# A change to a kernel

A Trainium2 kernel in Tile for eight cores. Each change is traced through the code before it is run; then its result is given, and at the end why.

## The inputs

From the reference program:

~~~python
D_MODEL = 1024
BATCH = 1
SEQ = 512
DEPTH = 2
CHUNK = 64
N_MIXERS = 4
Q_BLOCK = 128
EPS = 1e-6
NEG_INF = -1e30
CONV_WIDTH = 3
MLA_HEADS = 16
MLA_Q_LORA = 256
MLA_KV_LORA = 256
MLA_NOPE = 64
MLA_ROPE = 32
MLA_V = 64
ROPE_THETA = 10000.0
GMLP_BLOCK = 128
GMLP_HALF = 2 * D_MODEL
GMLP_GROUPS = 8
GMLP_GC = GMLP_HALF // GMLP_GROUPS
SWA_WINDOW = 128
WIN_CHUNKS = SWA_WINDOW // CHUNK
WIN_KEYS = WIN_CHUNKS * CHUNK
SWA_Q_HEADS = 16
SWA_KV_HEADS = 4
SWA_GROUP = SWA_Q_HEADS // SWA_KV_HEADS
SWA_HD = 64
REL_BUCKETS = 32
REL_MAX_DIST = 128
FFN_HIDDEN = ((8 * D_MODEL + 3 * 256 - 1) // (3 * 256)) * 256
kernel_name = "hybrid_chunk_causal_interleaved_trunk"
_drawn_inputs = setup_float32
def setup_float32(seed: int = 0) -> dict:
    key = jax.random.key(0)
    ks = iter(jax.random.split(key, 40))
    f32 = jnp.float32
    def w(shape, fan_in):
        return jax.random.normal(next(ks), shape, f32) * fan_in ** -0.5
    def gain(shape):
        return 1.0 + 0.05 * jax.random.normal(next(ks), shape, f32)
    na, nb, ncm, nd = (n_layers_of(m) for m in range(N_MIXERS))
    d = D_MODEL
    return {
        "x": jax.random.normal(next(ks), (BATCH, SEQ, d), f32),
        "norm_mix_g": gain((DEPTH, d)),
        "norm_ffn_g": gain((DEPTH, d)),
        "ffn_w_gate": w((DEPTH, d, FFN_HIDDEN), d),
        "ffn_w_up": w((DEPTH, d, FFN_HIDDEN), d),
        "ffn_w_down": w((DEPTH, FFN_HIDDEN, d), FFN_HIDDEN),
        "final_norm_g": gain((d,)),
        "rel_bias": 0.5 * jax.random.normal(next(ks), (REL_BUCKETS, SWA_Q_HEADS), f32),
        "conv_w_in": w((na, d, 3 * d), d),
        "conv_w": w((na, CONV_WIDTH, d), CONV_WIDTH),
        "conv_w_out": w((na, d, d), d),
        "mla_w_dq": w((nb, d, MLA_Q_LORA), d),
        "mla_q_norm_g": gain((nb, MLA_Q_LORA)),
        "mla_w_uq": w((nb, MLA_Q_LORA, MLA_HEADS * (MLA_NOPE + MLA_ROPE)), MLA_Q_LORA),
        "mla_w_dkv": w((nb, d, MLA_KV_LORA + MLA_ROPE), d),
        "mla_kv_norm_g": gain((nb, MLA_KV_LORA)),
        "mla_w_ukv": w((nb, MLA_KV_LORA, MLA_HEADS * (MLA_NOPE + MLA_V)), MLA_KV_LORA),
        "mla_w_o": w((nb, MLA_HEADS * MLA_V, d), MLA_HEADS * MLA_V),
        "gmlp_w_in": w((ncm, d, 2 * GMLP_HALF), d),
        "gmlp_ln_g": gain((ncm, GMLP_HALF)),
        "gmlp_ln_b": 0.02 * jax.random.normal(next(ks), (ncm, GMLP_HALF), f32),
        "gmlp_w_s": w((ncm, GMLP_GROUPS, GMLP_BLOCK, GMLP_BLOCK), GMLP_BLOCK),
        "gmlp_b_s": gain((ncm, GMLP_GROUPS, GMLP_BLOCK)),
        "gmlp_w_out": w((ncm, GMLP_HALF, d), GMLP_HALF),
        "swa_w_qkv": w((nd, d, (SWA_Q_HEADS + 2 * SWA_KV_HEADS) * SWA_HD), d),
        "swa_sinks": jax.random.normal(next(ks), (nd, SWA_Q_HEADS), f32),
        "swa_w_o": w((nd, SWA_Q_HEADS * SWA_HD, d), SWA_Q_HEADS * SWA_HD),
    }
def setup_float32(seed=0):
    import zlib
    import numpy as np
    out = dict(_drawn_inputs(seed))
    spreads = {}
    factors = {'mla_q_norm_g': 8.0, 'mla_kv_norm_g': 8.0}
    for name, (base, spread) in spreads.items():
        noise = np.random.default_rng([zlib.crc32(name.encode()), seed]).standard_normal(out[name].shape)
        drawn = base * np.exp(spread * noise) if base else spread * noise
        out[name] = __import__('jax').numpy.asarray(drawn.astype(out[name].dtype))
    for name, factor in factors.items():
        out[name] = (out[name] * factor).astype(out[name].dtype)
    return out
def setup_inputs():
    return {k: jnp.asarray(v).astype(jnp.bfloat16) for k, v in setup_float32(0).items()}
~~~

## The kernel

This version passes the check below. Parts that the changes do not touch are left out, as marked.

~~~python
import numpy as np
import concourse.bass as bass
import concourse.tile as tile
from concourse import mybir
_BF = mybir.dt.bfloat16
_F32 = mybir.dt.float32
_FR = mybir.dt.float32r
_FH = mybir.dt.float16
_ALU = mybir.AluOpType
_AF = mybir.ActivationFunctionType
_AX = mybir.AxisListType
_ALL = ("core_a", "core_b", "hbm")
_G = [list(range(8))]
_EPS = 1e-6
_NS = 2
def input_shard_spec() -> dict[str, tuple]:
    return {
        "ffn_w_gate": (None, None, _ALL),
        "ffn_w_up": (None, None, _ALL),
        "ffn_w_down": (None, _ALL, None),
        "conv_w": (None, None, _ALL),
        "conv_w_out": (None, _ALL, None),
        "mla_w_uq": (None, None, _ALL),
        "mla_w_ukv": (None, None, _ALL),
    }
def _rope_np():
    inv = 10000.0 ** (-np.arange(0, 32, 2, dtype=np.float32) / np.float32(32))
    ang = np.arange(512, dtype=np.float32)[:, None] * inv[None, :].astype(np.float32)
    c, s = np.cos(ang).T, np.sin(ang).T
    return np.concatenate([c, c, c, c, -s, s, -s, s], 0).astype(np.float32)
def _pe(mms, cols):
    return mms * max(cols * 0.00052, 0.018)
def _act(cols):
    return 0.15 + cols * 0.00066
def _dve(cols):
    return 0.07 + cols * 0.00104
_LAT = {"PE": 0.2, "A": 0.17, "D": 0.13, "N": 0.0}
class _Merge:
    def __init__(self, warm):
        self.free = {"PE": 5.4, "Q": 7.6}
        self.now = 0.0
        self.done = {}
        self.warm = warm
    def _start(self, t):
        h = t[4]
        if h[0] == "join":
            return max(t[3], self.done[h[1]]) if h[1] in self.done else None
        if h[0] == "T":
            return max(t[3], h[1])
        rdy = t[2] if len(h) > 2 and h[2] else t[3]
        return rdy if h[0] == "N" else max(rdy, self.free.get(h[0], 0.0))
    def load(self, us):
        self.free["Q"] = max(self.free["Q"], self.now + 0.6) + us
        return self.free["Q"] + 0.25
    def _bulk(self, t):
        return t[5] or len(t[4]) > 3
    def run(self, threads):
        live = []
        for i, g in enumerate(threads):
            self._advance(live, [g, i, 0.0, 0.0, None, False], 0.0)
        while live:
            c = [(st + (0.0 if self._bulk(t) else 0.0), self._bulk(t), t[1], i) for i, t in enumerate(live) for st in [self._start(t)] if st is not None]
            t = live.pop(min(c)[3])
            h = t[4]
            start = self._start(t)
            if h[0] in ("join", "T"):
                t[2] = t[3] = start
            else:
                par = len(h) > 2 and h[2]
                rdy = t[2] if par else t[3]
                end = start + h[1]
                if h[0] == "PE":
                    k = int((start - self.free.get("PE", 0.0) - 0.2) / 0.068)
                    if k > 0:
                        self.warm(k)
                if h[0] != "N":
                    self.free[h[0]] = end
                end += _LAT[h[0]]
                t[2] = rdy
                t[3] = max(t[3], end) if par else end
            self.now = t[3]
            self._advance(live, t, t[3])
    def _advance(self, live, t, now):
        while True:
# ... lines 85 to 93 left out
            else:
                t[4] = h
                live.append(t)
                return
def kernel(tc: tile.TileContext, ins: dict, outs: list) -> None:
    nc = tc.nc
    out = outs[0]
    n = 512 // _NS
    no = n // 8
    nj = n // 128
    JT = [(0, 128), (128, 128), (256, 96)]
    ident_d = nc.inline_tensor(np.eye(128, dtype=np.float32), name="ident_c")
    rope_d = nc.inline_tensor(_rope_np(), name="rope_c")
    sb = tc.sbuf_pool(name="sb", bufs=1)
    psp = tc.psum_pool(name="ps", bufs=7)
    tmp = tc.sbuf_pool(name="tmp", bufs=2)
    with sb as sb, psp as psp, tmp as tmp, tc.manual_schedule():
        def T(name, shape, dt=_BF, tag=None):
            return sb.tile(shape, dt, name=name, tag=tag or name)
        def W(name, shape, dt=_BF, bufs=2, tag=None):
            return tmp.tile(shape, dt, name=name, tag=tag or name, bufs=bufs)
        def PS(shape, dt=_F32, name="ps"):
            return psp.tile(shape, dt, name=name, tag="ps")
        nc.scalar.preload_act_table_set("natural_log_exp_and_others")
        x = ins["x"]
        x_own = T("x_own", [128, 1024])
        pid = nc.sync.partition_id()
        for s in range(_NS):
            nc.sync.dma_start(x_own[no * s:no * s + no, :], x[0, bass.ds(pid * no + s * n, no), :])
        ident_f = T("ident_f", [128, 128], _F32)
        nc.scalar.dma_start(ident_f[:], ident_d[:, :])
        gv = T("gv", [47, 128])
        nc.scalar.dma_start(gv[0:16, :], ins["norm_mix_g"].rearrange("l (k p) -> (l k) p", p=128))
        w_in = T("w_in", [128, 8, 3, 128])
        win_v = ins["conv_w_in"][0].rearrange("(k p) (g m) -> p k g m", p=128, g=3)
        for g in (1, 2, 0):
            nc.sync.dma_start(w_in[:, :, g, :], win_v[:, :, g, bass.ds(pid * 128, 128)])
        nc.sync.dma_start(gv[16:32, :], ins["norm_ffn_g"].rearrange("l (k p) -> (l k) p", p=128))
        nc.sync.dma_start(gv[32:40, :], ins["final_norm_g"].rearrange("(k p) -> k p", p=128))
        nc.sync.dma_start(gv[40:42, :], ins["mla_q_norm_g"].rearrange("l (k p) -> (l k) p", p=128))
        nc.sync.dma_start(gv[42:44, :], ins["mla_kv_norm_g"].rearrange("l (k p) -> (l k) p", p=128))
        nc.sync.dma_start(gv[44:47, :], ins["conv_w"][0, :, :])
        w_co = T("w_co", [128, 1, 1024])
        nc.gpsimd.memset(x_own[no * _NS:128, :], 0.0)
        pw = psp.tile([128, 512], _F32, name="pw", tag="pw", bufs=1)
        def warm(k):
            for _ in range(k):
                nc.tensor.matmul(pw[:, 0:128], junk[:], junk[:], start=True, stop=True)
        sched = _Merge(warm)
        junk = T("junk", [128, 128])
# ... lines 144 to 154 left out
        mhi = T("mhi", [128, 128], _FR)
        mneginf = T("mneginf", [128, 64], _FR)
# ... lines 157 to 170 left out
        ident = T("ident", [128, 128])
# ... lines 172 to 174 left out
        kT = [T(f"kT{h}", [97, 512], _FR) for h in range(2)]
        for h in range(2):
            nc.gpsimd.tensor_copy(kT[h][96:97, :], ident_f[96:97, 96:97].to_broadcast([1, 512]))
        gT = T("gT", [128, 47], _F32)
        def gcol(i, k, m):
            return gT[:, i:i + k].unsqueeze(2).to_broadcast([128, k, m])
        wg = [T(f"wg{l}", [128, 8, 352]) for l in range(2)]
        wu = [T(f"wu{l}", [128, 8, 352]) for l in range(2)]
        wd = [T(f"wd{l}", [128, 3, 1024]) for l in range(2)]
        w_dc = T("w_dc", [128, 8, 640])
        nc.gpsimd.memset(w_dc[:, :, 576:640], 0.0)
        w_uq = T("w_uq", [128, 2, 192])
        w_ukv = T("w_ukv", [128, 2, 256])
        rope = T("rope", [128, 512], _F32)
        lnm = [T(f"lnm{s}", [128, no], _F32) for s in range(_NS)]
        grb = [T(f"grb{s}", [128, 8, no], _F32) for s in range(_NS)]
        rope_own = [T(f"rope_own{s}", [64, no], _F32) for s in range(_NS)]
        w_qa = T("w_qa", [128, 2, 128])
        w_qb = T("w_qb", [128, 2, 128])
        w_kn = T("w_kn", [128, 2, 128])
        w_v = T("w_v", [128, 2, 128])
        w_o = T("w_o", [128, 8, 1024])
        def after(dst, src):
            nc.gpsimd.tensor_copy(dst, src)
        def load(t, view, src, us):
            if src is not None:
                after(t[0:1, 0, 0:1], src)
            nc.sync.dma_start(t, view)
            sched.load(us)
        def ld_g(l, src):
            load(wg[l][:], ins["ffn_w_gate"][l].rearrange("(k p) m -> p k m", p=128), src, 2.15)
        def ld_u(l, src):
            load(wu[l][:], ins["ffn_w_up"][l].rearrange("(k p) m -> p k m", p=128), src, 2.15)
        def ld_d(l, src):
            load(wd[l][:, 0:2, :], ins["ffn_w_down"][l, 0:256, :].rearrange("(j p) m -> p j m", p=128), src, 2.15)
            nc.sync.dma_start(wd[l][0:96, 2, :], ins["ffn_w_down"][l, 256:352, :])
        def ld_o(q, src):
            load(w_o[:, 4 * q:4 * q + 4, :], ins["mla_w_o"][0].rearrange("(k p) m -> p k m", p=128)[:, 4 * q:4 * q + 4, :], src, 3.15)
        def ld_up():
            load(w_uq[:], ins["mla_w_uq"][0].rearrange("(k p) m -> p k m", p=128), None, 0.55)
            load(w_ukv[:], ins["mla_w_ukv"][0].rearrange("(k p) m -> p k m", p=128), None, 0.37)
            nc.sync.dma_start(rope[:], rope_d[:, :])
            for s in range(_NS):
                for i in range(2):
                    nc.sync.dma_start(rope_own[s][32 * i:32 * i + 32, :],
                                      rope_d[64 * i:64 * i + 32, bass.ds(pid * no + s * n, no)])
            sched.load(0.9)
        def ld_dq(src):
            load(w_dc[:, :, 0:256], ins["mla_w_dq"][0].rearrange("(k p) m -> p k m", p=128), src, 1.6)
        def ld_dkv(src):
            load(w_dc[:, :, 256:544], ins["mla_w_dkv"][0].rearrange("(k p) m -> p k m", p=128), src, 1.8)
        def t_prep():
            yield "N", 5.0
            yield "D", 0.3
            nc.vector.tensor_copy(w_dc[:, :, 544:560], w_dc[:, :, 528:544])
            nc.vector.tensor_copy(w_dc[:, :, 560:576], w_dc[:, :, 512:528])
            q4 = w_uq[:].rearrange("p a (h c) -> p a h c", h=2)
            kv4 = w_ukv[:].rearrange("p a (h c) -> p a h c", h=2)
            def hv(t, o, w):
                return t[:, :, o:o + 2 * w].rearrange("p a (h c) -> p a h c", h=2)
            yield "D", 0.3
            nc.vector.tensor_copy(hv(w_kn, 0, 64), kv4[:, :, :, 0:64])
            nc.vector.tensor_copy(hv(w_v, 0, 64), kv4[:, :, :, 64:128])
            yield "D", 0.3
            nc.vector.tensor_copy(hv(w_qb, 0, 32), q4[:, :, :, 64:96])
            nc.vector.tensor_copy(hv(w_qb, 64, 32)[:, :, :, 0:16], q4[:, :, :, 80:96])
            yield "D", 0.3
            nc.vector.tensor_copy(hv(w_qb, 64, 32)[:, :, :, 16:32], q4[:, :, :, 64:80])
            nc.vector.tensor_copy(hv(w_qa, 0, 64), q4[:, :, :, 0:64])
            return "prep"
        hG = [[T(f"hG{s}{i}", [128, 8, 4 * no], _FH) for i in range(2)] for s in range(_NS)]
        yA = [[T(f"yA{s}{i}", [128, 8, 4 * no]) for i in range(2)] for s in range(_NS)]
        cG = [T(f"cG{s}", [128, 8, 5 * no], _FH) for s in range(_NS)]
        oA = [T(f"oA{s}", [128, 8, no]) for s in range(_NS)]
        bufs = [*hG[0], *hG[1], *yA[0], *yA[1], *cG, *oA]
        qT = [T(f"qT{h}", [97, 512], _FR) for h in range(2)]
        with tc.collective(replica_groups=_G, shared_outs=[b[:] for b in bufs], sems=16 * _NS) as cc:
            sems = list(cc.sems)
            def gather(dst, src, us, pat="R p f -> S p R f", **sizes):
                sem = sems.pop()
                kw = dict(sizes=sizes) if sizes else {}
                inc = cc.remote_dma_broadcast_einops(dst, src, remote_sem=sem, repeat=pat, **kw)
                return sem, inc, dst, sched.load(us)
            def a2a(dst, src, us):
                sem = sems.pop()
                inc = cc.remote_dma_broadcast_einops(dst, src, remote_sem=sem, rearrange="R p (S t) -> S p R t")
                return sem, inc, dst, sched.load(us)
            def land(t):
                cc.wait_inc(t[0], t[1], acquire=[t[2]])
            def rsqrt(dst, src, p=128):
                nc.scalar.activation(dst, src, _AF.Ln, bias=eps[0:p, :])
                nc.scalar.activation(dst, dst, _AF.Exp, scale=-0.5)
            def gather_h(s, emit):
                exs = []
                for i in range(2):
                    yield "D", _dve(n // 2)
                    h = W(f"h{i}", [128, 4, no], _FH)
                    emit(h, i)
                    exs.append(gather(hG[s][i][:], h[:].rearrange("p k t -> p (k t)"), 0.73))
                return h, exs
            def hview(s, k):
                return hG[s][k // 4][:].rearrange("p r (k t) -> p r k t", k=4)[:, :, k % 4, :]
            def down(s, key, w, srcs, ch, dt):
                exs = []
                for i in range(2):
                    y = W(f"y{i}", [128, 8, 4, no], dt)
                    yv = y[:].rearrange("p r k t -> p k r t")
                    def evac(i, yv, q, c, p, e):
                        yield e, (_dve if e == "D" else _act)(c * n)
                        if e == "D":
                            nc.vector.tensor_copy(yv[:, q:q + c], p[:])
                        else:
                            nc.scalar.activation(yv[:, q:q + c], p[:], _AF.Copy)
                        return key + (i, q)
                    pieces = ((0, 2, "A"), (2, 1, "D"), (3, 1, "A")) if i else ((0, 2, "A"), (2, 2, "D"))
                    for q, c, e in pieces:
                        for b in range(c):
                            yield "PE", _pe(len(srcs), n), q + b + i > 0, "bulk"
                            if b == 0:
                                p = PS([128, c, 8, no])
                            m = 4 * i + q + b
                            for j, (o, r) in enumerate(ch):
                                nc.tensor.matmul(p[:, b, :, :], w[0:r, j, 128 * m:128 * m + 128], srcs[j][0:r, :],
                                                 start=j == 0, stop=j == len(ch) - 1)
                        yield "fork", evac(i, yv, q, c, p, e)
                    if i == 0:
                        y0, p0 = y, pieces
                        yield "fork", send(s, key, y0, p0, 0, exs)
                yield from send(s, key, y, pieces, 1, exs)
                yield "join", key + ("sent", 0)
                return y, exs
            def send(s, key, y, pieces, i, exs):
                for q, _, _ in pieces:
                    yield "join", key + (i, q)
                dst = yA[s][i][:]
                if y.dtype != _BF:
                    dst = dst.bitcast(y.dtype)
                exs.insert(i, a2a(dst, y[:].rearrange("p r k t -> p (r k t)"), 0.73))
                return key + ("sent", i)
            def reduce(s, p, exs, ide, dt):
                for i in range(2):
                    yield "T", exs[i][3]
                    yield "PE", _pe(8, n // 2)
                    land(exs[i])
                    src = yA[s][i][:]
                    if dt != _BF:
                        src = src.bitcast(dt)
                    for r in range(8):
                        nc.tensor.matmul(p[:, 4 * i:4 * i + 4, :], ide[:], src[:, r, :], start=False, stop=i == 1 and r == 7)
            h0x = {}
            def keep(xr, p):
                yield "D", _dve(n)
                nc.vector.tensor_copy(xr[:], p[:])
                return ("x", xr.name)
            def stream(s):
                t0 = s * n
                if s == 0:
                    p0 = no * _NS
                    yield "T", 3.7
                    yield "A", 0.6
                    sq = W("sq0", [128, 512], tag="row", bufs=1)
                    ms = W("ms0", [128, 2], _F32)
                    nc.scalar.activation(sq[0:p0, :], x_own[0:p0, 0:512], _AF.Square, scale=1.0 / 32, accum_out=ms[0:p0, 0:1])
                    yield "D", 0.6, True
                    sq1 = W("sq1", [128, 512], tag="row1", bufs=1)
# ... lines 340 to 354 left out
                    for k in range(8):
                        nc.tensor.transpose(pt[:, k, :], xn[0:p0, 128 * k:128 * k + 128], ident_h[0:p0, 0:p0])
                    yield "D", 0.1, True
                    nc.vector.tensor_copy(gT[:, 0:16], pg[:])
                    for i in range(_NS):
                        def emit(h, b):
                            nc.vector.tensor_tensor(h[:], pt[:, 4 * b:4 * b + 4, no * i:no * i + no], gcol(4 * b, 4, no), op=_ALU.mult)
                        hx, h0x[i] = yield from gather_h(i, emit)
                        if i == 1:
                            load(w_co[:], ins["conv_w_out"][0].rearrange("p (k m) -> p k m", k=1), hx[0:1, 0, 0:1], 0.76)
                            ld_g(0, None)
                            ld_u(0, None)
                            ld_up()
                        yield "sig", ("h0", i)
                yield "join", ("h0", s)
                yield "T", h0x[s][1][3]
                ps3 = []
                for g in (1, 2, 0):
                    yield "PE", _pe(8, n)
                    if g == 1:
                        land(h0x[s][0])
                        land(h0x[s][1])
                    p = PS([128, n])
                    for k in range(8):
                        nc.tensor.matmul(p[:], w_in[:, k, g, :], hview(s, k), start=k == 0, stop=k == 7)
                    ps3.append(p)
                    if g == 1:
                        pc = p
# ... lines 383 to 409 left out
                if s == 0:
                    ld_d(0, y[0:1, 0, 0, 0:1])
                yield "PE", _pe(8, no)
                p = PS([128, 8, no])
                for m in range(8):
                    nc.tensor.matmul(p[:, m, :], x_own[:, 128 * m:128 * m + 128], ident[:, no * s:no * s + no], start=m == 0, stop=False)
                yield from reduce(s, p, exs, ident_h, _FH)
                xr = T(f"x1_{s}", [128, 8, no], _FR)
                yield "fork", keep(xr, p), True
                def stats(src):
                    yield "A", _act(n)
                    sq = W("sq", [128, 8, no])
                    nc.scalar.activation(sq[:], src, _AF.Square)
                    yield "PE", _pe(8, no)
                    pm = PS([128, no])
                    for k in range(8):
                        nc.tensor.matmul(pm[:], ones_ms[:], sq[:, k, :], start=k == 0, stop=k == 7)
                    return pm
                def xgain(src, gi, xg):
                    yield "D", _dve(n)
                    nc.vector.tensor_tensor(xg[:], src, gcol(gi, 8, no), op=_ALU.mult)
                    return ("xg", s, gi)
                def ffn(l, gi, src):
# ... lines 433 to 437 left out
                    if l == 0:
                        nc.scalar.activation(lnm[s][:], pm[:], _AF.Ln, bias=eps[:])
                        nc.scalar.activation(rb[:, 0, :], lnm[s][:], _AF.Exp, scale=-0.5)
                    else:
                        rsqrt(rb[:, 0, :], pm[:])
                    yield "join", ("xg", s, gi)
                    def emit(h, i):
                        nc.vector.tensor_tensor(h[:], xg[:, 4 * i:4 * i + 4, :], rb[:].to_broadcast([128, 4, no]), op=_ALU.mult)
                    h, exs = yield from gather_h(s, emit)
                    if l == 0:
                        nc.gpsimd.tensor_tensor(grb[s][:], gcol(8, 8, no), rb[:].to_broadcast([128, 8, no]), op=_ALU.mult)
                    if l == 0:
                        if s == 0:
                            ld_dq(h[0:1, 0, 0:1])
                        else:
                            ld_dkv(h[0:1, 0, 0:1])
                            ld_o(0, h[0:1, 0, 0:1])
                            ld_o(1, h[0:1, 0, 0:1])
                            yield "fork", t_prep(), True
                    yield "T", exs[0][3]
                    pgs, pus, sgs = {}, {}, {}
                    def mm(wt, j):
# ... lines 460 to 487 left out
                    def act(j):
                        w = JT[j][1]
                        yield "D", _dve(n)
                        a = W("xu", [128, n], _F32)
                        nc.vector.tensor_tensor(a[0:w, :], pus[j][:], xss[j][0:w, :], op=_ALU.mult)
                        yield "join", ("sig", s, l, j)
                        yield "D", _dve(n)
                        hd = W("hd", [128, n], bufs=6)
                        nc.vector.tensor_tensor(hd[0:w, :], a[0:w, :], sgs[j][0:w, :], op=_ALU.mult)
                        hid[j] = hd
                        return ("hid", s, l, j)
                    first = True
                    for op, j in (("g", 0), ("g", 1), ("u", 0), ("g", 2), ("u", 1), ("u", 2)):
# ... lines 501 to 508 left out
                        else:
                            pus[j] = yield from mm(wu, j)
                            yield "fork", act(j), True
                    for j in range(3):
                        yield "join", ("hid", s, l, j)
                    y, exs = yield from down(s, ("y", s, l), wd[l], hid, JT, _BF)
                    if l == 0 and s == 0:
                        ld_g(1, y[0:1, 0, 0, 0:1])
                        ld_u(1, y[0:1, 0, 0, 0:1])
                    yield "join", ("x", xr.name)
                    yield "PE", _pe(1, n)
                    p = PS([128, 8, no])
                    nc.tensor.matmul(p[:], ident_r[:], xr[:], start=True, stop=False)
                    yield from reduce(s, p, exs, ident, _BF)
                    return p
# ... lines 524 to 580 left out
                nc.scalar.activation(rb[:], rb[:], _AF.Exp, scale=-0.5)
                yield "D", _dve(4 * no)
                nc.vector.tensor_tensor(c[:, 0:4, :].rearrange("p (b a) t -> p b a t", b=2),
                                        csg[:].rearrange("p (b a) t -> p b a t", b=2),
                                        rb[:].unsqueeze(2).to_broadcast([128, 2, 2, no]), op=_ALU.mult)
                ex = gather(cG[s][:], c[:].rearrange("p a t -> p (a t)"), 0.91)
                if s == 0:
                    ld_d(1, c[0:1, 0, 0:1])
                yield "T", ex[3]
                cv = cG[s][:].rearrange("p r (a t) -> p r a t", a=5)
                yield "PE", _pe(2, n)
                land(ex)
                pb = PS([128, n])
                for a in range(2):
# ... lines 595 to 602 left out
                def evac_q():
                    yield "D", 0.55
                    q0 = W("q0", [128, n], _F32, tag="f0")
                    nc.vector.tensor_tensor(q0[:], pb[:], rope[:, t0:t0 + n], op=_ALU.mult)
                    q1 = W("q1", [64, n], _F32, tag="f1")
                    nc.vector.tensor_copy(q1[:], q0[64:128, :])
                    for h in range(2):
                        yield "D", 0.5
                        nc.vector.tensor_copy(kT[h][64:96, t0:t0 + n].rearrange("p (r t) -> p r t", r=8), cv[64:96, :, 4, :])
                        nc.vector.tensor_tensor(qT[h][64:96, t0:t0 + n], q0[32 * h:32 * h + 32, :], q1[32 * h:32 * h + 32, :], op=_ALU.add)
                        yield "sig", ("qr", s, h)
                    return ("qr", s)
                def evac_k():
                    for h in range(2):
                        yield "A", 2 * _act(n) - 0.1
                        nc.scalar.activation(kT[h][0:64, t0:t0 + n], pk[64 * h:64 * h + 64, :], _AF.Copy)
                        nc.scalar.activation(qT[h][0:64, t0:t0 + n], pa[64 * h:64 * h + 64, :], _AF.Copy)
                        yield "sig", ("k", s, h)
                    return ("k", s)
                def vproj():
                    ckv = W("ckv", [128, 2, n], _FH)
                    yield "D", 0.25
                    nc.vector.tensor_copy(ckv[:].rearrange("p a (r t) -> p a r t", r=8), cv[:, :, 2:4, :].rearrange("p r a t -> p a r t"))
                    yield "PE", _pe(4, 128)
                    pv = PS([128, nj, 2, 64])
                    for i in range(nj):
                        for a in range(2):
                            nc.tensor.matmul(pv[:, i, :, :], ckv[:, a, 128 * i:128 * i + 128], w_v[:, a, :], start=a == 0, stop=a == 1)
                    yield "D", _dve(n)
                    nc.vector.tensor_copy(v1[:, t0 // 128:t0 // 128 + nj, :, 0:64], pv[:])
                    return ("v", s)
# ... lines 634 to 637 left out
                def head(h):
# ... lines 639 to 655 left out
                    for i in range(nj):
                        col = h * nj + i
                        nc.tensor.matmul(pm[:, 128 * i:128 * i + 128], mneg[:, col:col + 1].to_broadcast([128, 128]), ident[:], start=True, stop=True)
                    yield "D", _dve(n)
                    nc.vector.tensor_copy(qT[h][96:97, t0:t0 + n], pm[96:97, :])
                    pts = []
                    for kp in range(nk // 2):
                        pS = PS([128, 512])
                        at = 0
                        for kt in (2 * kp, 2 * kp + 1):
                            qs = max(t0, 128 * kt)
                            w = t0 + n - qs
                            diag = 128 * kt >= t0
                            yield "PE", _pe(1, w + 64 * diag), kt > 0
                            nc.tensor.matmul(pS[:, at:at + w], kT[h][:, 128 * kt:128 * kt + 128], qT[h][:, qs:t0 + n], start=True, stop=not diag)
                            if diag:
                                nc.tensor.matmul(pS[:, at:at + 64], mhi[:], mneginf[:], start=False, stop=True)
                            pts.append((kp, at - (qs - t0)))
                            at += w
                        yield "A", _act(at), kp > 0
                        pt = W("pT", [128, 512], bufs=4)
                        nc.scalar.activation(pt[:, 0:at], pS[:, 0:at], _AF.Exp, scale=sc)
                        pts[-2:] = [(pt, o) for _, o in pts[-2:]]
                    yield "join", ("v", 0)
                    yield "join", ("v", s)
                    yield "PE", 0.035 * nj * nk
                    po[h] = PS([128, nj, 65], name=f"po{h}")
                    for i in range(nj):
                        j = t0 // 128 + i
                        for kt in range(j + 1):
                            pt, o = pts[kt]
# ... lines 687 to 704 left out
                for i in range(nj):
                    nc.tensor.transpose(pT[:, 128 * i:128 * i + 128], ot[:, i, :, :].rearrange("p h c -> p (h c)"), ident[:])
                yield "A", _act(n)
                o = W("o", [128, n])
                nc.scalar.activation(o[:], pT[:], _AF.Copy)
                ex = a2a(oA[s][:], o[:], 0.18)
                yield "T", ex[3]
                yield "join", ("x", xr.name)
                for m in range(8):
                    if m % 2 == 0:
# ... lines 715 to 735 left out
                rs = W("rs", [no, 1], _F32)
                rsqrt(rs[:], pm[:], no)
                def fin(i):
                    return hG[s][i][:].rearrange("p r f -> p (r f)").bitcast(_BF).rearrange("p (s f) -> p s f", s=nj)
                fx = {}
                def store(i, pt):
                    f = W(f"fo{i}", [no, 512], bufs=1)
                    if i == 0:
                        yield "D", _dve(512)
                        nc.vector.tensor_scalar(f[:], pt[:].rearrange("t k p -> t (k p)"), rs[:], None, op0=_ALU.mult)
                    else:
                        yield "A", _act(512)
                        nc.scalar.activation(f[:], pt[:].rearrange("t k p -> t (k p)"), _AF.Copy, scale=rs[:])
                    fx[i] = gather(fin(i), f[:], 0.73, "R (p s) f -> S (R p) s f", s=nj)
                    return ("f", s, i)
                for i in range(2):
                    yield "PE", 0.5, True
                    pt = PS([no, 4, 128])
                    for k in range(4):
                        nc.tensor.transpose(pt[:, k, :], xg[:, 4 * i + k, :], ident_f[:])
                    yield "fork", store(i, pt)
                for i in range(2):
                    yield "join", ("f", s, i)
                    yield "T", fx[i][3]
                    land(fx[i])
                    nc.sync.dma_start(out[0, s * n:s * n + n, 512 * i:512 * i + 512].rearrange("(q s) f -> q s f", s=nj), fin(i))
            sched.run([stream(s) for s in range(_NS)])
~~~

## The check

Each version is built for the chip and then run in the instruction-level simulator with its race detector on. The run must end, and the outputs must be finite and agree with the reference within bounds. A version can fail by a data race, a semaphore race, a deadlock, NaN or inf, wrong values, a read of memory that it has not written, or a refusal by the build. The simulator fills memory that was never written with NaN and refuses most reads of bytes that still belong to an earlier tile. Tile gives a tile its slot at its first write; tiles of one tag take their slots in the order in which the code first writes them, while other ready work may be reordered; a deadlock over slots is found when the kernel is built.

## Change 1, to the kernel above

~~~diff
--- before.py
+++ after.py
@@ -12,7 +12,9 @@
 _ALL = ("core_a", "core_b", "hbm")
 _G = [list(range(8))]
 _EPS = 1e-6
-_NS = 2
+_SZ = [128, 128, 128, 128]
+_NS = len(_SZ)
+_AT = [sum(_SZ[:i]) for i in range(_NS)]
 def input_shard_spec() -> dict[str, tuple]:
     return {
         "ffn_w_gate": (None, None, _ALL),
@@ -98,9 +100,9 @@
 def kernel(tc: tile.TileContext, ins: dict, outs: list) -> None:
     nc = tc.nc
     out = outs[0]
-    n = 512 // _NS
-    no = n // 8
-    nj = n // 128
+    NO = [z // 8 for z in _SZ]
+    OA = [t // 8 for t in _AT]
+    NH = [z // 128 for z in _SZ]
     JT = [(0, 128), (128, 128), (256, 96)]
     ident_d = nc.inline_tensor(np.eye(128, dtype=np.float32), name="ident_c")
     rope_d = nc.inline_tensor(_rope_np(), name="rope_c")
@@ -111,7 +113,7 @@
         def T(name, shape, dt=_BF, tag=None):
             return sb.tile(shape, dt, name=name, tag=tag or name)
         def W(name, shape, dt=_BF, bufs=2, tag=None):
-            return tmp.tile(shape, dt, name=name, tag=tag or name, bufs=bufs)
+            return tmp.tile(shape, dt, name=name, tag=f"{tag or name}_{shape}", bufs=bufs)
         def PS(shape, dt=_F32, name="ps"):
             return psp.tile(shape, dt, name=name, tag="ps")
         nc.scalar.preload_act_table_set("natural_log_exp_and_others")
@@ -119,7 +121,7 @@
         x_own = T("x_own", [128, 1024])
         pid = nc.sync.partition_id()
         for s in range(_NS):
-            nc.sync.dma_start(x_own[no * s:no * s + no, :], x[0, bass.ds(pid * no + s * n, no), :])
+            nc.sync.dma_start(x_own[OA[s]:OA[s] + NO[s], :], x[0, bass.ds(pid * NO[s] + _AT[s], NO[s]), :])
         ident_f = T("ident_f", [128, 128], _F32)
         nc.scalar.dma_start(ident_f[:], ident_d[:, :])
         gv = T("gv", [47, 128])
@@ -134,7 +136,7 @@
         nc.sync.dma_start(gv[42:44, :], ins["mla_kv_norm_g"].rearrange("l (k p) -> (l k) p", p=128))
         nc.sync.dma_start(gv[44:47, :], ins["conv_w"][0, :, :])
         w_co = T("w_co", [128, 1, 1024])
-        nc.gpsimd.memset(x_own[no * _NS:128, :], 0.0)
+        nc.gpsimd.memset(x_own[64:128, :], 0.0)
         pw = psp.tile([128, 512], _F32, name="pw", tag="pw", bufs=1)
         def warm(k):
             for _ in range(k):
@@ -186,9 +188,9 @@
         w_uq = T("w_uq", [128, 2, 192])
         w_ukv = T("w_ukv", [128, 2, 256])
         rope = T("rope", [128, 512], _F32)
-        lnm = [T(f"lnm{s}", [128, no], _F32) for s in range(_NS)]
-        grb = [T(f"grb{s}", [128, 8, no], _F32) for s in range(_NS)]
-        rope_own = [T(f"rope_own{s}", [64, no], _F32) for s in range(_NS)]
+        lnm = [T(f"lnm{s}", [128, NO[s]], _F32) for s in range(_NS)]
+        grb = [T(f"grb{s}", [128, 8, NO[s]], _F32) for s in range(_NS)]
+        rope_own = [T(f"rope_own{s}", [64, NO[s]], _F32) for s in range(_NS)]
         w_qa = T("w_qa", [128, 2, 128])
         w_qb = T("w_qb", [128, 2, 128])
         w_kn = T("w_kn", [128, 2, 128])
@@ -209,7 +211,13 @@
             load(wd[l][:, 0:2, :], ins["ffn_w_down"][l, 0:256, :].rearrange("(j p) m -> p j m", p=128), src, 2.15)
             nc.sync.dma_start(wd[l][0:96, 2, :], ins["ffn_w_down"][l, 256:352, :])
         def ld_o(q, src):
-            load(w_o[:, 4 * q:4 * q + 4, :], ins["mla_w_o"][0].rearrange("(k p) m -> p k m", p=128)[:, 4 * q:4 * q + 4, :], src, 3.15)
+            load(w_o[:, 2 * q:2 * q + 2, :], ins["mla_w_o"][0].rearrange("(k p) m -> p k m", p=128)[:, 2 * q:2 * q + 2, :], src, 1.58)
+        rest = [lambda src, q=q: ld_o(q, src) for q in range(4)] + [lambda src, f=f: f(1, src) for f in (ld_g, ld_u, ld_d)]
+        slots = [2 * _NS]
+        def spare(src):
+            for _ in range(-(-len(rest) // slots[0])):
+                rest.pop(0)(src)
+            slots[0] -= 1
         def ld_up():
             load(w_uq[:], ins["mla_w_uq"][0].rearrange("(k p) m -> p k m", p=128), None, 0.55)
             load(w_ukv[:], ins["mla_w_ukv"][0].rearrange("(k p) m -> p k m", p=128), None, 0.37)
@@ -217,7 +225,7 @@
             for s in range(_NS):
                 for i in range(2):
                     nc.sync.dma_start(rope_own[s][32 * i:32 * i + 32, :],
-                                      rope_d[64 * i:64 * i + 32, bass.ds(pid * no + s * n, no)])
+                                      rope_d[64 * i:64 * i + 32, bass.ds(pid * NO[s] + _AT[s], NO[s])])
             sched.load(0.9)
         def ld_dq(src):
             load(w_dc[:, :, 0:256], ins["mla_w_dq"][0].rearrange("(k p) m -> p k m", p=128), src, 1.6)
@@ -242,13 +250,13 @@
             nc.vector.tensor_copy(hv(w_qb, 64, 32)[:, :, :, 16:32], q4[:, :, :, 64:80])
             nc.vector.tensor_copy(hv(w_qa, 0, 64), q4[:, :, :, 0:64])
             return "prep"
-        hG = [[T(f"hG{s}{i}", [128, 8, 4 * no], _FH) for i in range(2)] for s in range(_NS)]
-        yA = [[T(f"yA{s}{i}", [128, 8, 4 * no]) for i in range(2)] for s in range(_NS)]
-        cG = [T(f"cG{s}", [128, 8, 5 * no], _FH) for s in range(_NS)]
-        oA = [T(f"oA{s}", [128, 8, no]) for s in range(_NS)]
-        bufs = [*hG[0], *hG[1], *yA[0], *yA[1], *cG, *oA]
+        hG = [[T(f"hG{s}{i}", [128, 8, 8 // NH[s] * NO[s]], _FH) for i in range(NH[s])] for s in range(_NS)]
+        yA = [[T(f"yA{s}{i}", [128, 8, 8 // NH[s] * NO[s]]) for i in range(NH[s])] for s in range(_NS)]
+        cG = [T(f"cG{s}", [128, 8, 5 * NO[s]], _FH) for s in range(_NS)]
+        oA = [T(f"oA{s}", [128, 8, NO[s]]) for s in range(_NS)]
+        bufs = [b for g in (*hG, *yA) for b in g] + [*cG, *oA]
         qT = [T(f"qT{h}", [97, 512], _FR) for h in range(2)]
-        with tc.collective(replica_groups=_G, shared_outs=[b[:] for b in bufs], sems=16 * _NS) as cc:
+        with tc.collective(replica_groups=_G, shared_outs=[b[:] for b in bufs], sems=sum(4 + 6 * k for k in NH)) as cc:
             sems = list(cc.sems)
             def gather(dst, src, us, pat="R p f -> S p R f", **sizes):
                 sem = sems.pop()
@@ -266,18 +274,21 @@
                 nc.scalar.activation(dst, dst, _AF.Exp, scale=-0.5)
             def gather_h(s, emit):
                 exs = []
-                for i in range(2):
-                    yield "D", _dve(n // 2)
-                    h = W(f"h{i}", [128, 4, no], _FH)
-                    emit(h, i)
+                m = 8 // NH[s]
+                for i in range(NH[s]):
+                    yield "D", _dve(m * NO[s])
+                    h = W(f"h{i}", [128, m, NO[s]], _FH)
+                    emit(h, m * i, m)
                     exs.append(gather(hG[s][i][:], h[:].rearrange("p k t -> p (k t)"), 0.73))
                 return h, exs
             def hview(s, k):
-                return hG[s][k // 4][:].rearrange("p r (k t) -> p r k t", k=4)[:, :, k % 4, :]
+                m = 8 // NH[s]
+                return hG[s][k // m][:].rearrange("p r (k t) -> p r k t", k=m)[:, :, k % m, :]
             def down(s, key, w, srcs, ch, dt):
+                n, no = _SZ[s], NO[s]
                 exs = []
-                for i in range(2):
-                    y = W(f"y{i}", [128, 8, 4, no], dt)
+                for i in range(NH[s]):
+                    y = W(f"y{i}", [128, 8, 8 // NH[s], no], dt)
                     yv = y[:].rearrange("p r k t -> p k r t")
                     def evac(i, yv, q, c, p, e):
                         yield e, (_dve if e == "D" else _act)(c * n)
@@ -286,7 +297,10 @@
                         else:
                             nc.scalar.activation(yv[:, q:q + c], p[:], _AF.Copy)
                         return key + (i, q)
-                    pieces = ((0, 2, "A"), (2, 1, "D"), (3, 1, "A")) if i else ((0, 2, "A"), (2, 2, "D"))
+                    if NH[s] == 1:
+                        pieces = ((0, 4, "A"), (4, 2, "D"), (6, 2, "A"))
+                    else:
+                        pieces = ((0, 2, "A"), (2, 1, "D"), (3, 1, "A")) if i else ((0, 2, "A"), (2, 2, "D"))
                     for q, c, e in pieces:
                         for b in range(c):
                             yield "PE", _pe(len(srcs), n), q + b + i > 0, "bulk"
@@ -297,11 +311,9 @@
                                 nc.tensor.matmul(p[:, b, :, :], w[0:r, j, 128 * m:128 * m + 128], srcs[j][0:r, :],
                                                  start=j == 0, stop=j == len(ch) - 1)
                         yield "fork", evac(i, yv, q, c, p, e)
-                    if i == 0:
-                        y0, p0 = y, pieces
-                        yield "fork", send(s, key, y0, p0, 0, exs)
-                yield from send(s, key, y, pieces, 1, exs)
-                yield "join", key + ("sent", 0)
+                    yield "fork", send(s, key, y, pieces, i, exs)
+                for i in range(NH[s]):
+                    yield "join", key + ("sent", i)
                 return y, exs
             def send(s, key, y, pieces, i, exs):
                 for q, _, _ in pieces:
@@ -312,24 +324,25 @@
                 exs.insert(i, a2a(dst, y[:].rearrange("p r k t -> p (r k t)"), 0.73))
                 return key + ("sent", i)
             def reduce(s, p, exs, ide, dt):
-                for i in range(2):
+                m = 8 // NH[s]
+                for i in range(NH[s]):
                     yield "T", exs[i][3]
-                    yield "PE", _pe(8, n // 2)
+                    yield "PE", _pe(8, m * NO[s])
                     land(exs[i])
                     src = yA[s][i][:]
                     if dt != _BF:
                         src = src.bitcast(dt)
                     for r in range(8):
-                        nc.tensor.matmul(p[:, 4 * i:4 * i + 4, :], ide[:], src[:, r, :], start=False, stop=i == 1 and r == 7)
+                        nc.tensor.matmul(p[:, m * i:m * i + m, :], ide[:], src[:, r, :], start=False, stop=i == NH[s] - 1 and r == 7)
             h0x = {}
             def keep(xr, p):
-                yield "D", _dve(n)
+                yield "D", _dve(8 * xr.shape[2])
                 nc.vector.tensor_copy(xr[:], p[:])
                 return ("x", xr.name)
             def stream(s):
-                t0 = s * n
+                t0, n, no, nj = _AT[s], _SZ[s], NO[s], _SZ[s] // 128
                 if s == 0:
-                    p0 = no * _NS
+                    p0 = 64
                     yield "T", 3.7
                     yield "A", 0.6
                     sq = W("sq0", [128, 512], tag="row", bufs=1)
@@ -357,23 +370,23 @@
                     yield "D", 0.1, True
                     nc.vector.tensor_copy(gT[:, 0:16], pg[:])
                     for i in range(_NS):
-                        def emit(h, b):
-                            nc.vector.tensor_tensor(h[:], pt[:, 4 * b:4 * b + 4, no * i:no * i + no], gcol(4 * b, 4, no), op=_ALU.mult)
+                        def emit(h, k, m):
+                            nc.vector.tensor_tensor(h[:], pt[:, k:k + m, OA[i]:OA[i] + NO[i]], gcol(k, m, NO[i]), op=_ALU.mult)
                         hx, h0x[i] = yield from gather_h(i, emit)
-                        if i == 1:
+                        if i == _NS - 1:
                             load(w_co[:], ins["conv_w_out"][0].rearrange("p (k m) -> p k m", k=1), hx[0:1, 0, 0:1], 0.76)
                             ld_g(0, None)
                             ld_u(0, None)
                             ld_up()
                         yield "sig", ("h0", i)
                 yield "join", ("h0", s)
-                yield "T", h0x[s][1][3]
+                yield "T", h0x[s][-1][3]
                 ps3 = []
                 for g in (1, 2, 0):
                     yield "PE", _pe(8, n)
                     if g == 1:
-                        land(h0x[s][0])
-                        land(h0x[s][1])
+                        for e in h0x[s]:
+                            land(e)
                     p = PS([128, n])
                     for k in range(8):
                         nc.tensor.matmul(p[:], w_in[:, k, g, :], hview(s, k), start=k == 0, stop=k == 7)
@@ -412,7 +425,7 @@
                 yield "PE", _pe(8, no)
                 p = PS([128, 8, no])
                 for m in range(8):
-                    nc.tensor.matmul(p[:, m, :], x_own[:, 128 * m:128 * m + 128], ident[:, no * s:no * s + no], start=m == 0, stop=False)
+                    nc.tensor.matmul(p[:, m, :], x_own[:, 128 * m:128 * m + 128], ident[:, OA[s]:OA[s] + no], start=m == 0, stop=False)
                 yield from reduce(s, p, exs, ident_h, _FH)
                 xr = T(f"x1_{s}", [128, 8, no], _FR)
                 yield "fork", keep(xr, p), True
@@ -441,18 +454,16 @@
                     else:
                         rsqrt(rb[:, 0, :], pm[:])
                     yield "join", ("xg", s, gi)
-                    def emit(h, i):
-                        nc.vector.tensor_tensor(h[:], xg[:, 4 * i:4 * i + 4, :], rb[:].to_broadcast([128, 4, no]), op=_ALU.mult)
+                    def emit(h, k, m):
+                        nc.vector.tensor_tensor(h[:], xg[:, k:k + m, :], rb[:].to_broadcast([128, m, no]), op=_ALU.mult)
                     h, exs = yield from gather_h(s, emit)
                     if l == 0:
                         nc.gpsimd.tensor_tensor(grb[s][:], gcol(8, 8, no), rb[:].to_broadcast([128, 8, no]), op=_ALU.mult)
                     if l == 0:
                         if s == 0:
                             ld_dq(h[0:1, 0, 0:1])
-                        else:
+                        elif s == 1:
                             ld_dkv(h[0:1, 0, 0:1])
-                            ld_o(0, h[0:1, 0, 0:1])
-                            ld_o(1, h[0:1, 0, 0:1])
                             yield "fork", t_prep(), True
                     yield "T", exs[0][3]
                     pgs, pus, sgs = {}, {}, {}
@@ -512,9 +523,8 @@
                     for j in range(3):
                         yield "join", ("hid", s, l, j)
                     y, exs = yield from down(s, ("y", s, l), wd[l], hid, JT, _BF)
-                    if l == 0 and s == 0:
-                        ld_g(1, y[0:1, 0, 0, 0:1])
-                        ld_u(1, y[0:1, 0, 0, 0:1])
+                    if l == 0:
+                        spare(y[0:1, 0, 0, 0:1])
                     yield "join", ("x", xr.name)
                     yield "PE", _pe(1, n)
                     p = PS([128, 8, no])
@@ -583,9 +593,8 @@
                 nc.vector.tensor_tensor(c[:, 0:4, :].rearrange("p (b a) t -> p b a t", b=2),
                                         csg[:].rearrange("p (b a) t -> p b a t", b=2),
                                         rb[:].unsqueeze(2).to_broadcast([128, 2, 2, no]), op=_ALU.mult)
-                ex = gather(cG[s][:], c[:].rearrange("p a t -> p (a t)"), 0.91)
-                if s == 0:
-                    ld_d(1, c[0:1, 0, 0:1])
+                ex = gather(cG[s][:], c[:].rearrange("p a t -> p (a t)"), 0.91 * n / 256)
+                spare(c[0:1, 0, 0:1])
                 yield "T", ex[3]
                 cv = cG[s][:].rearrange("p r (a t) -> p r a t", a=5)
                 yield "PE", _pe(2, n)
@@ -658,26 +667,29 @@
                         nc.tensor.matmul(pm[:, 128 * i:128 * i + 128], mneg[:, col:col + 1].to_broadcast([128, 128]), ident[:], start=True, stop=True)
                     yield "D", _dve(n)
                     nc.vector.tensor_copy(qT[h][96:97, t0:t0 + n], pm[96:97, :])
-                    pts = []
-                    for kp in range(nk // 2):
-                        pS = PS([128, 512])
-                        at = 0
-                        for kt in (2 * kp, 2 * kp + 1):
-                            qs = max(t0, 128 * kt)
-                            w = t0 + n - qs
-                            diag = 128 * kt >= t0
-                            yield "PE", _pe(1, w + 64 * diag), kt > 0
-                            nc.tensor.matmul(pS[:, at:at + w], kT[h][:, 128 * kt:128 * kt + 128], qT[h][:, qs:t0 + n], start=True, stop=not diag)
-                            if diag:
-                                nc.tensor.matmul(pS[:, at:at + 64], mhi[:], mneginf[:], start=False, stop=True)
-                            pts.append((kp, at - (qs - t0)))
-                            at += w
-                        yield "A", _act(at), kp > 0
-                        pt = W("pT", [128, 512], bufs=4)
-                        nc.scalar.activation(pt[:, 0:at], pS[:, 0:at], _AF.Exp, scale=sc)
-                        pts[-2:] = [(pt, o) for _, o in pts[-2:]]
-                    yield "join", ("v", 0)
-                    yield "join", ("v", s)
+                    pts = {}
+                    group, at = [], 0
+                    for kt in range(nk):
+                        qs = max(t0, 128 * kt)
+                        w = t0 + n - qs
+                        if not group:
+                            pS = PS([128, 512])
+                        diag = 128 * kt >= t0
+                        yield "PE", _pe(1, w + 64 * diag), kt > 0
+                        nc.tensor.matmul(pS[:, at:at + w], kT[h][:, 128 * kt:128 * kt + 128], qT[h][:, qs:t0 + n], start=True, stop=not diag)
+                        if diag:
+                            nc.tensor.matmul(pS[:, at:at + 64], mhi[:], mneginf[:], start=False, stop=True)
+                        group.append((kt, at - (qs - t0)))
+                        at += w
+                        if kt == nk - 1 or at + t0 + n - max(t0, 128 * kt + 128) > 512:
+                            yield "A", _act(at), kt > 0
+                            pt = W("pT", [128, 512], bufs=4)
+                            nc.scalar.activation(pt[:, 0:at], pS[:, 0:at], _AF.Exp, scale=sc)
+                            for k, o in group:
+                                pts[k] = (pt, o)
+                            group, at = [], 0
+                    for i in range(s + 1):
+                        yield "join", ("v", i)
                     yield "PE", 0.035 * nj * nk
                     po[h] = PS([128, nj, 65], name=f"po{h}")
                     for i in range(nj):
@@ -707,7 +719,7 @@
                 yield "A", _act(n)
                 o = W("o", [128, n])
                 nc.scalar.activation(o[:], pT[:], _AF.Copy)
-                ex = a2a(oA[s][:], o[:], 0.18)
+                ex = a2a(oA[s][:], o[:], 0.18 * n / 256)
                 yield "T", ex[3]
                 yield "join", ("x", xr.name)
                 for m in range(8):
@@ -736,7 +748,11 @@
                 rs = W("rs", [no, 1], _F32)
                 rsqrt(rs[:], pm[:], no)
                 def fin(i):
-                    return hG[s][i][:].rearrange("p r f -> p (r f)").bitcast(_BF).rearrange("p (s f) -> p s f", s=nj)
+                    if NH[s] == 1:
+                        t = hG[s][0][:].rearrange("p r f -> p (r f)")[:, 512 * nj * i:512 * nj * i + 512 * nj]
+                    else:
+                        t = hG[s][i][:].rearrange("p r f -> p (r f)")
+                    return t.bitcast(_BF).rearrange("p (s f) -> p s f", s=nj)
                 fx = {}
                 def store(i, pt):
                     f = W(f"fo{i}", [no, 512], bufs=1)
@@ -746,7 +762,7 @@
                     else:
                         yield "A", _act(512)
                         nc.scalar.activation(f[:], pt[:].rearrange("t k p -> t (k p)"), _AF.Copy, scale=rs[:])
-                    fx[i] = gather(fin(i), f[:], 0.73, "R (p s) f -> S (R p) s f", s=nj)
+                    fx[i] = gather(fin(i), f[:], 0.73 * n / 256, "R (p s) f -> S (R p) s f", s=nj)
                     return ("f", s, i)
                 for i in range(2):
                     yield "PE", 0.5, True
@@ -758,5 +774,5 @@
                     yield "join", ("f", s, i)
                     yield "T", fx[i][3]
                     land(fx[i])
-                    nc.sync.dma_start(out[0, s * n:s * n + n, 512 * i:512 * i + 512].rearrange("(q s) f -> q s f", s=nj), fin(i))
+                    nc.sync.dma_start(out[0, t0:t0 + n, 512 * i:512 * i + 512].rearrange("(q s) f -> q s f", s=nj), fin(i))
             sched.run([stream(s) for s in range(_NS)])
~~~

### Trace

1. Diff in order.
- Constants: `_SZ` is four 128s, `_NS` 4, `_AT` 0/128/256/384.
- Per stream: `NO` 16, `OA` 0/16/32/48, `NH` 1.
- `W` appends the shape to the tag.
- The x load, `lnm`, `grb` and `rope_own` use the new sizes; the memset starts at a literal 64.
- `ld_o` becomes quarters; `rest`, `slots` and `spare` spread seven weight loads.
- `hG` and `yA` become one `[128, 8, 128]` tile per stream; semaphores become `sum(4 + 6 * k)`.
- `gather_h`, `hview`, `down` and `reduce` run over `NH`.
- The prologue emits four gathers; conv lands every item of `h0x[s]`.
- The FFN emit is reshaped; the load sites change.
- Attention scores are grouped up to 512 columns; joins cover every ("v", i).
- `fin` slices one `hG` tile into two halves; the store uses `t0`.

2. Are the rows of `x_own` all written? The loads fill partitions 0-15, 16-31, 32-47 and 48-63, from x rows `pid*16 + 128*s`. The memset covers 64-127. The x matmuls contract all 128 partitions with `ident[:, OA[s]:OA[s] + no]`, so the zeros matter and are present. The prologue transposes `p0 = 64` rows, and stream i takes columns 16i to 16i+15.

3. Do the buffers fit the exchanges? For `gather_h`, m = 8: `h` is `[128, 8, 16]`, flattened to 128 columns, which matches `hG` `[128, 8, 128]`. `hview(s, 7)` picks index 7 of k = 8 and gives 8 by 16 = 128 columns. In `a2a`, `y` flattens to 1024 = 8 x 128. `oA` takes `o` `[128, 128]` as S = 8, t = 16. `cG` holds 5 x 16 = 80 per rank. All agree.

4. Does the semaphore count run out? Per stream: one h for conv, two for the FFNs, three y, one c, one o, two final gathers, total 10. `4 + 6` = 10, so 40 for four streams. The old form gives 6 + 6 + 4 = 16 each, which matches the removed `16 * _NS`. Each exchange pops its own semaphore, so no wait can be met by another exchange's increment.

5. `down`, with pieces (0,4), (4,2), (6,2). The first tile is `[128, 4, 8, 16]` fp32 = 512 values, exactly one 2 KiB bank. `m = 4 * i + q + b` covers 0 to 7 with i = 0. Four accumulation groups share a bank, each finished before the next starts. The Trainium skill says (PSUM) that a starting matmul clears written bits, not data, so finished columns survive. The send joins (key, 0, q) for q = 0, 4, 6; each evac returns those keys.

6. `reduce`: the x matmuls start only at m = 0 and fill eight 16-column blocks of one bank. Then `p[:, 0:8, :]` accumulates eight ranks, with stop at i = 0, r = 7. The bits are set over all 128 columns by then, so the sum adds.

7. Can a peer overwrite `hG` or `yA` while it is being read? The layer 0 h gather follows `reduce` on the sender, which needed every core's conv y, and each y was computed after that core's `hG` reads. The next y in turn follows a gather from every peer that is emitted after its `reduce`. The final gathers follow layer 1's `reduce` likewise. Collapsing halves into one tile leaves this chain whole.

8. `fin`: flattened `hG` has 1024 two-byte columns. i = 0 takes 0-511 and i = 1 takes 512-1023. `f` is `[16, 512]`; R by p = 128 rows, s = 1. The store writes rows t0 to t0+127. The halves are disjoint, so the first store may overlap the second arrival.

9. `spare`: 7 entries over 8 calls. Divisions: 7/8, 6/7, 5/6, ..., 1/2 each round up to 1, then 0/1 gives 0. All seven are issued. Is each ahead of its reader? The fourth call must precede the first read of `w_o`; the fifth to seventh must precede layer 1 in stream 0. Stream 0 alone gives two calls, so streams 1 to 3 must supply the rest. Stream 0 still has attention, an exchange and a layer 1 gather after its second call, while the others trail it by roughly one phase. Each FFN costs about 48 gate/up and 24 down matmuls at 0.067, near 4.8 us. No join enforces the order, so this is a timing margin, likely but not closed.

10. Attention. s = 0: nk = 1, one tile of 128. s = 1: at = 128 and the next width 128 makes 256, so one group. s = 3: four widths reach 512 and the group ends at kt = 3. `pts[kt]` is filled with offset `at` because qs = t0. The mask adds to columns of the block just started. Joins on ("v", 0..s) cover all `v1` rows read. The joins for `kT` of earlier streams lie in omitted lines of `head`.

11. Could four streams exhaust the slots? PSUM has seven. Among the tiles that need a later tensor-engine instruction before release are the `reduce` accumulators, at most one per stream, so four; the tiles that `down` and the attention scores fill over several yields need one too while they are being filled, and finished tiles are evacuated by the vector or scalar engine. With only one stream in conv, its three `ps3` tiles belong to a stream that holds no accumulator yet, giving 3 + 3 = 6. These counts alone show no cycle.

12. Two-deep SBUF tags shared by four streams: `xg` is written by the vector engine and last read by the emit, also on the vector engine. Would two other streams' `xgain` come before stream 0's emit? The span is about 1.4 us (0.4 square, 0.35 stats, then Ln and Exp). The h and y exchanges are at least 0.73 apart, and a down costs 1.6, so the third lies later. The margin is thin, and engine contention could narrow it. `hd` has six slots and three per stream; the tensor engine frees them in emission order. `pT` has four, now one per head.

13. Space: per-stream tiles halve while streams double. Splitting tags by shape adds little.

14. The omitted lines of `ffn` hold its landing code. The printed `exs` has one item, and how those lines index it is not shown; nothing is concluded.

15. Forecast. Shapes, semaphores, banks and reuse orders agree. The riskiest places are slot cycles over two-deep tags (deadlock) and the unjoined `spare` order (a read of unwritten weights); both rest on modelled timing that appears sufficient. The riskiest new access is the half slice of `hG` in `fin`, closed by the disjoint 512-column ranges. A pass is the more likely outcome, with deadlock next.

Verdict before the run: it passes the check (chance of passing: 60 in 100).

### Result

The version deadlocked.

~~~text
concourse.bass_interp.DeadlockException: Deadlock detected!
Tile xg_700 (needed by I-723, InstTensorTensor from kernel.py::443) is waiting for a slot of tag 'xg_[128, 8, 16]' of pool 'tmp' (bufs=2); all of that tag's slots are held by xg_665, xg_676.
If the tiles on a line above must be live at the same time, raise bufs= for their tag or give some of them another tag.
Core 0, ins I-725, InstActivation from kernel.py::435 deadlocked waiting for instruction I-723, InstTensorTensor from kernel.py::443 to complete in instruction I-725
Core 0, ins I-727, InstTensorTensor from kernel.py::458 deadlocked waiting for instruction I-723, InstTensorTensor from kernel.py::443 to start in instruction I-727
Core 0, ins I-728, InstRemoteDMABroadcastHostgenTriggerAnt from kernel.py::264 deadlocked waiting for instruction I-727, InstTensorTensor from kernel.py::458 to complete in instruction I-728
Core 0, ins I-729, InstTensorTensor from kernel.py::461 deadlocked waiting for instruction I-728, InstRemoteDMABroadcastHostgenTriggerAnt from kernel.py::264 to start in instruction I-729
Core 0, ins I-730, InstTensorCopy from kernel.py::200 deadlocked waiting for instruction I-727, InstTensorTensor from kernel.py::458 to complete in instruction I-730
Core 0, ins I-730, InstTensorCopy from kernel.py::200 deadlocked waiting for instruction I-729, InstTensorTensor from kernel.py::461 to start in instruction I-730
Core 0, ins I-731, InstDMACopy from kernel.py::204 deadlocked waiting for instruction I-730, InstTensorCopy from kernel.py::200 to complete in instruction I-731
Core 0, ins I-733, InstActivation from kernel.py::452 deadlocked waiting for instruction I-725, InstActivation from kernel.py::435 to start in instruction I-733
Core 0, ins I-734, InstActivation from kernel.py::453 deadlocked waiting for instruction I-733, InstActivation from kernel.py::452 to complete in instruction I-734
Core 0, ins I-740, InstTensorCopy from kernels/t
~~~

## Trying a fix

Step 12 named this danger and dismissed it by modelled time: xg_665 and xg_676 hold both slots of `xg_[128, 8, 16]` when I-723 writes xg_700, ahead of an emit that would free one. Four streams need twice the depth, for `hd`, `pT` and the other `W` tags too.

~~~diff
--- before.py
+++ after.py
@@ -114,5 +114,5 @@
             return sb.tile(shape, dt, name=name, tag=tag or name)
         def W(name, shape, dt=_BF, bufs=2, tag=None):
-            return tmp.tile(shape, dt, name=name, tag=f"{tag or name}_{shape}", bufs=bufs)
+            return tmp.tile(shape, dt, name=name, tag=f"{tag or name}_{shape}", bufs=2 * bufs)
         def PS(shape, dt=_F32, name="ps"):
             return psp.tile(shape, dt, name=name, tag="ps")
~~~

`xg` gets four slots, one per stream, `hd` twelve and `pT` eight, so the depth per stream is that of the passing kernel. Tiles whose width follows the stream have halved, so doubling them costs about the old space; `pT` adds 4 KiB per partition. The emission order is unchanged. What may still show is a cycle over the seven PSUM slots, which cannot be doubled, or an unordered weight load from `spare`; a pass is slightly more likely. Chance of passing: 57 in 100.

The patched version passed the check.

The run bears out the slot shortage and the cure for `xg`: one slot per stream under this order, though not run on a chip. Doubling every `W` tag at once is wider than that; no run showed that `hd`, `pT` or the one-slot tags needed it. It gives up some space, and besides `pT` the full-width `sq0`, `sq1`, `fo0` and `fo1` grow too. The `h0` and `y0` tiles had not halved: they kept their size and lost the partner tags `h1` and `y1`, so doubling them costs the old space as well. The unjoined `spare` loads are a place to mend.

## Why change 1 failed

`tc.manual_schedule()` keeps the vector queue in the order that `_Merge` writes, so a tag needs a slot for every tile live at once in that order. A stream keeps at most one `xg` live in the printed lines: in `ffn`, `emit` reads it before the stream's next `xgain`. By those lines, two streams with two slots were safe on any interleaving; the other uses of `xg` lie partly in left-out lines. `_SZ = [128, 128, 128, 128]` made four streams of one shape, which the shape in the tag cannot separate.

On a chip. The build stops while the instructions are being ordered, so no program exists and nothing reaches a chip.

The trace in hindsight. Step 12 found the right tag and asked the right question, though only of stream 0's `emit`, then closed it on modelled time: "a down costs 1.6, so the third lies later". It quoted no join, wait or slot count that keeps a third `xgain` behind the first `emit`. It also called `emit` the last reader of `xg`, on the vector engine, while the closing loop reads an `xg` with `nc.tensor.transpose(pt[:, k, :], xg[:, 4 * i + k, :], ident_f[:])`; where that tile is written is left out. Step 15 repeated that the modelled timing "appears sufficient".

The figure was also the wrong one. 1.6 is 8 x `_pe(3, 128)`, the FFN's down. Layer 0's `xgain` follows conv's output projection, whose weight `w_co` is `[128, 1, 1024]`: one chunk, so 8 x 0.067 = 0.53. Two exchange gaps of 0.73 make 1.46, against a span that the step itself put at 1.4.

The same step gave `hd` three of six slots per stream without setting the twelve tiles of four streams against the six. Four users against `bufs=2`, with one in-order vector queue, showed the risk before the run.

Step 9's unjoined `spare` order also stands in the patched version, with eight calls for seven loads. That version ran to its end and passed, so the order held in this schedule; it still rests on the modelled times and not on a join.

To carry over. When a change raises the number of interleaved streams in a manually ordered kernel, compare, for each rotating tag, its `bufs` with the tiles that all streams sharing that exact tag can hold live at once. Where those tiles can outnumber the slots, look for a join or data dependence that places the releasing read before the next first write; modelled durations do not provide one.
